# A change to a kernel

A Trainium2 kernel in raw Bass. Each change is traced through the code before it is run; then its result is given, and at the end why.

## The inputs

From the reference program:

~~~python
D_MODEL = 2048
BATCH = 1
SEQ = 256
DEPTH = 2
PLE_DIM = 256
D_FF = 4 * D_MODEL
NORM_EPS = 1e-6
ROPE_THETA = 500000.0
ROPE_FRACTION = 4
QBLK = 128
A_WIDTH = D_MODEL // 2
A_DV = 128
A_HEADS = A_WIDTH // A_DV
A_DC = A_DV // 2
A_IN = 3 * A_WIDTH
DIFF_SUBLN_EPS = 1e-5
B_WIDTH = D_MODEL // 2
B_HEAD = 64
B_HEADS = B_WIDTH // B_HEAD
DECAY_LORA = max(32, int(round(1.8 * D_MODEL ** 0.5 / 32)) * 32)
AAA_LORA = max(32, int(round(1.8 * D_MODEL ** 0.5 / 32)) * 32)
GATE_LORA = max(32, int(round(0.6 * D_MODEL ** 0.8 / 32)) * 32)
B_IN = 3 * B_WIDTH + DECAY_LORA + AAA_LORA + GATE_LORA
LNX_EPS = 64e-5
AB_IN = A_IN + B_IN
C_HEADS = 16
C_HEAD_DIM = D_MODEL // C_HEADS
C_KV_HEADS = 4
C_REP = C_HEADS // C_KV_HEADS
C_WIDTH = C_HEADS * C_HEAD_DIM
IDX_HEADS = 16
IDX_DIM = 64
TOPK_MAX = 256
LN_EPS = 1e-6
C_IN = C_WIDTH + 2 * C_KV_HEADS * C_HEAD_DIM + IDX_HEADS * IDX_DIM + IDX_DIM + IDX_HEADS
kernel_name = 'hybrid_diffattn_rwkv7_dsa_block'
~~~

The reference program's inputs, by name, type and shape:

~~~text
x: float32 [1, 256, 2048]
p: float32 [2, 1, 256, 256]
positions: int32 [1, 256]
mix_pre_g: float32 [2, 2048]
mix_post_g: float32 [2, 2048]
mlp_pre_g: float32 [2, 2048]
mlp_post_g: float32 [2, 2048]
w_mlp_up: float32 [2, 2048, 8192]
w_mlp_down: float32 [2, 8192, 2048]
w_ple_proj: float32 [2, 256, 2048]
w_ple_gate: float32 [2, 2048, 2048]
ple_post_g: float32 [2, 2048]
ab_w_in: float32 [1, 2048, 6592]
ab_w_out: float32 [1, 2048, 2048]
diff_lq1: float32 [1, 64]
diff_lk1: float32 [1, 64]
diff_lq2: float32 [1, 64]
diff_lk2: float32 [1, 64]
diff_subln_g: float32 [1, 128]
rwkv_mu: float32 [1, 3520]
rwkv_w0: float32 [1, 1024]
rwkv_w2: float32 [1, 96, 1024]
rwkv_a0: float32 [1, 1024]
rwkv_a2: float32 [1, 96, 1024]
rwkv_g2: float32 [1, 256, 1024]
rwkv_k_k: float32 [1, 1024]
rwkv_k_a: float32 [1, 1024]
rwkv_r_k: float32 [1, 16, 64]
rwkv_lnx_g: float32 [1, 1024]
rwkv_lnx_b: float32 [1, 1024]
c_w_in: float32 [1, 2048, 4176]
c_w_out: float32 [1, 2048, 2048]
idx_k_g: float32 [1, 64]
idx_k_b: float32 [1, 64]
~~~

## The kernel

This version passes the check below. Parts that the changes do not touch are left out, as marked.

~~~python
from contextlib import ExitStack, contextmanager
import math
import numpy as np
import concourse.bass as bass
from concourse import mybir
F32 = mybir.dt.float32
F32R = mybir.dt.float32r
BF16 = mybir.dt.bfloat16
I32 = mybir.dt.int32
ALU = mybir.AluOpType
ACT = mybir.ActivationFunctionType
AX = mybir.AxisListType
P = 128
T = 256
TT = T // P
D = 2048
# ... lines 17 to 19 left out
AW = 1024
BW = 1024
A_HEADS, A_DV, A_DC = 8, 128, 64
B_HEADS, BH = 16, 64
LW, LA, LG = 96, 96, 256
B_IN = 3 * BW + LW + LA + LG
A_IN = 3 * AW
# ... lines 27 to 36 left out
W = 512
# ... lines 38 to 40 left out
def plan_slabs(plan):
    base, s = {}, 0
# ... lines 43 to 51 left out
        self.eng, self.sem, self.n, self.extra = eng, sem, 0, 0
# ... lines 53 to 63 left out
def build(nc, A, plan=FULL):
    base = plan_slabs(plan)
    ctx = ExitStack()
    sems = {}
    def sem(name):
        if name not in sems:
            sems[name] = ctx.enter_context(nc.semaphore(name))
        return sems[name]
# ... lines 72 to 74 left out
    def at(name, shape, dt, kb):
        size = int(np.prod(shape[1:])) * (2 if dt == BF16 else 4)
        assert kb * KB + size <= arena_bytes, name
        return nc.alloc_sbuf_tensor_at(name, shape, dt, offset=int(origin + kb * KB))
    psum = ctx.enter_context(nc.psum_tensor("psum", [P, 8 * 512], F32))
    bank = [psum[:, i * 512:(i + 1) * 512] for i in range(8)]
# ... lines 81 to 87 left out
    m_su = at("m_su", [P, P], F32, 112.5)
    m_ui = at("m_ui", [P, P], F32, 113)
# ... lines 90 to 114 left out
    za = at("za", [P, TT, A_IN], F32, 120)
# ... lines 116 to 123 left out
    cau3 = at("cau3", [P, 3 * P], F32, 194.5)
    rt = at("rt", [P, 4, 64], F32, 196)
    lqk = at("lqk", [P, 4, A_DC], F32, 197)
# ... lines 127 to 151 stand in the diff
    bon = at("bon", [P, TT, B_HEADS], F32, 118)
    nrm = at("nrm", [P, TT, B_HEADS], F32, 118.125)
    WL = at("WL", [P, 8, 4], F32, 118.25)
    XT = [[at(f"{n}T{tt}", [P, 8, P], F32, (80 + 4 * i, (124, 128, 136, 140)[i])[tt])
           for i, n in enumerate(("A", "B", "K", "R"))] for tt in range(TT)]
    tmp_set = [[at(f"{n}{s}", [P, 4, P], F32, 96 + 2 * i + 8 * s) for i, n in
                enumerate(("MT", "Ti", "Y1"))] for s in range(2)]
    NT = at("NT", [P, 16, P], F32, 16)
# ... lines 160 to 167 stand in the diff
        v = w.rearrange("(Q q k p) n -> Q q p k n", q=4, k=4, p=P)
        return [v[Q, q] for q in range(4)]
    order = []
    for st_ in plan:
        order += {"ab": ["ab_in", "ab_out"], "c": ["c_in", "c_out"]}.get(st_, [st_])
    width = lambda st: C_W if st == "c_in" else W
    nxt = {a: (order[i + 1] if i + 1 < len(order) else None) for i, a in enumerate(order)}
    prv = {a: (order[i - 1] if i else None) for i, a in enumerate(order)}
    read_out = {"ab_in": ("ev_ab_in", 1, 12), "ab_out": ("m_sq", 2, 3), "c_in": ("ev_c_in", 1, 8),
# ... lines 177 to 190 left out
        before = order[:order.index(st)] if st in order else order
        return sem(kind), sum(counts[kind](a) for a in before) + v
    landed = [sem(f"landed{q}") for q in range(4)]
    hi_ready, lo_ready = sem("hi_ready"), sem("lo_ready")
    mm_used = sem("mm_used")
    def load_slab(sp, s, w, col, n, first=False):
        for q in range(4):
            if not first:
                sp.wait_ge(lo_ready, 4 * s - 3 + q)
            sp.dma_start(raw[:, q, :, 0:n], w[q][:, :, bass.ds(col, n)]).then_inc(landed[q], 16)
    def split_hi(act, s, q, n=W, fresh=False):
        act.wait_ge(landed[q], 16 * (s + 1))
        if not fresh:
            act.wait_ge(mm_used, 4 * s + q - 1)
        act.activation(whi[:, q % 2, :, 0:n], raw[:, q, :, 0:n], ACT.Copy).then_inc(hi_ready, 1)
    def split_lo(dve, s, q, n=W):
        dve.wait_ge(hi_ready, 4 * s + q + 1)
        dve.tensor_tensor(wlo[:, q % 2, :, 0:n], raw[:, q, :, 0:n], whi[:, q % 2, :, 0:n].bitcast(F32),
                          ALU.subtract).then_inc(lo_ready, 1)
    def mm_slab(pe, s, par_, n=W, free=None, before=None, lhs=(uTh, uTl)):
        if free:
            pe.wait_ge(*free)
        for q in range(4):
            if before:
                before(q)
            pe.wait_ge(lo_ready, 4 * s + q + 1)
# ... lines 217 to 225 left out
            last.then_inc(mm_used, 1)
# ... lines 227 to 302 left out
    def rsqrt(dve, link, x):
        n = x.free_size()
        y, t = nwt[:, 0, 0:n], nwt[:, 1, 0:n]
        link(dve.tensor_scalar(y.bitcast(I32), x.bitcast(I32), 1, None, ALU.logical_shift_right))
        link(dve.tensor_scalar(y.bitcast(I32), y.bitcast(I32), -1.0, float(0x5F3759DF), ALU.mult, ALU.add))
        for i in range(3):
            link(dve.tensor_tensor(t, y, y, ALU.mult))
            link(dve.scalar_tensor_tensor(out=t, in0=t, scalar=-0.5, in1=x, op0=ALU.mult, op1=ALU.mult))
            last = dve.scalar_tensor_tensor(out=y if i < 2 else x, in0=t, scalar=1.5, in1=y, op0=ALU.add,
                                            op1=ALU.mult)
            if i < 2:
                link(last)
        return last
# ... lines 316 to 324 left out
        for tt in range(TT):
# ... lines 326 to 362 left out
    def pool_setup(pool):
        n = [0]
        def link(ins):
            ins.then_inc(chain, 1)
            n[0] += 1
            pool.wait_ge(chain, n[0])
# ... lines 369 to 401 left out
        with nc.allow_non_contiguous_dma(reason="256 positions"):
            pool.dma_start(posi[:], A["positions"][0].rearrange("(t p) -> p t", p=P)).then_inc(sem("pos_in"), 16)
    def act_setup(act):
        act.wait_ge(sem("gpre_T"), 1)
        act.activation(gpre[:], bank[7][:, 0:4 * KT], ACT.Copy).then_inc(sem("gpre_ready"), 1)
# ... lines 407 to 412 left out
    def step(fn, eng, s, st, nn, done, n=None, mid=None, skip=False):
# ... lines 414 to 471 left out
    def mlp_act(act, l, Q):
        st = f"mlp{l}"
        first = isinstance(Q, int)
        for r in range(8):
            s, j, par_ = base[st] + 8 * Q + r, r % 4, (base[st] + r) % 2
            def relu():
                act.wait_ge(mm_used, 4 * s + 4)
                if first and r == 0:
                    act.wait_ge(*mark("rstd", st, 1))
                for tt in range(TT):
                    last = act.activation(hid[:, j % 2, tt, :], bank[2 * par_ + tt][:], ACT.Relu,
                                          scale=rstd_h[:, tt:tt + 1])
# ... lines 484 to 495 left out
    def mlp_dve(dve, l, Q):
        st = f"mlp{l}"
        first = isinstance(Q, int)
        for r in range(8):
# ... lines 500 to 506 left out
            def add():
                dve.wait_ge(mm_used, 4 * s + 4)
# ... lines 509 to 536 left out
    def ple_act(act, l):
        st = f"ple{l}"
        act.wait_ge(*mark("pT_mm", st, 1))
        act.activation(pT[:], bank[7][:], ACT.Copy).then_inc(sem("pT"), 1)
        act_first(act, st, base[st], W, None)
        for j in range(4):
            s = base[st] + j
            def sigmoid():
                act.wait_ge(mm_used, 4 * s + 4)
# ... lines 546 to 565 left out
    def out_act(act, st, fresh=False):
# ... lines 567 to 570 left out
        for j in range(4):
            s = base[st] + j
            def keep():
                act.wait_ge(mm_used, 4 * s + 4)
# ... lines 575 to 596 left out
    def tr_pe(pe, name, groups, banks, first_waits=()):
        for w in first_waits:
            pe.wait_ge(*w)
        for g, items in enumerate(groups):
            if g >= len(banks):
                o = g - len(banks)
                pe.wait_ge(sem(f"{name}_out{o % 2}"), o // 2 + 1)
            for i, x in enumerate(items):
                rows = x.shape[1]
                last = pe.transpose(bank[banks[g % len(banks)]][0:rows, i * P:(i + 1) * P], x, ident[:])
            last.then_inc(sem(f"{name}_tr"), 1)
# ... lines 608 to 622 left out
    def trig_dve(dve, link):
# ... lines 624 to 627 left out
        for tt in range(TT):
# ... lines 629 to 640 left out
        link(dve.scalar_tensor_tensor(out=kq, in0=ang, scalar=-1.0, in1=ang, op0=ALU.mult, op1=ALU.max))
        dve.tensor_scalar(cosT[:], kq, -1.0, math.pi / 2, ALU.mult, ALU.add).then_inc(sem("angles"), 1)
# ... lines 643 to 658 left out
    N_AB = len(ab_slabs)
    R0 = 6
    H0 = 4
    def ab_in_pe(pe):
        st, b = "ab_in", base["ab_in"]
        ev = sem("ev_ab_in")
        for i, (_, _, n) in enumerate(ab_slabs):
# ... lines 666 to 668 left out
            def before(q):
                hd = i - H0
                if q == 0 and 1 <= hd <= A_HEADS:
                    head_weights_pe(pe, hd - 1)
                if q == 0 and 0 <= hd < A_HEADS:
                    head_transposes_pe(pe, hd)
                if q == 1 and 1 <= hd <= A_HEADS:
                    head_values_pe(pe, hd - 1)
                if q == 2 and 0 <= hd < A_HEADS:
# ... lines 678 to 683 stand in the diff
        prologue(split_hi, act, st)
        act_first(act, st, b, W, GAIN[st], h_squares(act, st))
        trig_act(act)
        act.wait_ge(sem("lam_sums"), 1)
        act.activation(lam[:, 0:2], lam[:, 0:2], ACT.Exp).then_inc(sem("lam_exp"), 1)
        act.wait_ge(*mark("rstd", st, 1))
        for i, (dst, col, n) in enumerate(ab_slabs):
            s, hd = b + i, i - H0
            if i:
                split_hi(act, s, 2, n)
# ... lines 694 to 699 stand in the diff
                nn = ab_slabs[i + 1][2]
                split_hi(act, s + 1, 0, nn)
                if i - 10 in range(TT):
                    lora_out_act(act, i - 10)
                split_hi(act, s + 1, 1, nn)
            act.wait_ge(mm_used, 4 * s + 4)
            for tt in range(TT):
                last = act.activation(dst[:, tt, col:col + n], bank[2 * (s % 2) + tt][:, 0:n], ACT.Copy,
                                      scale=rstd_h[:, tt:tt + 1])
# ... lines 709 to 713 left out
            if i == 8:
                act.wait_ge(sem("mixed"), 1)
                x = zb[:, :, 3 * BW:3 * BW + LW]
                act.activation(x, x, ACT.Tanh).then_inc(sem("lora_act"), 1)
                x = zb[:, :, 3 * BW + LW + LA:B_IN]
                act.activation(x, x, ACT.Sigmoid).then_inc(sem("lora_act"), 1)
    def ab_in_pool(pool):
        for i, n in enumerate(("diff_lq1", "diff_lk1", "diff_lq2", "diff_lk2")):
            pool.dma_start(lqk[:, i, :], A[n][0].partition_broadcast(P)).then_inc(sem("attn_in"), 16)
        pool.wait_ge(*mark("h_sq", "ab_in", 8))
        pool.dma_start(subg[:], A["diff_subln_g"][0].partition_broadcast(P)).then_inc(sem("subg_in"), 16)
        pool.wait_ge(sem("consts"), N_CONSTS)
# ... lines 726 to 731 stand in the diff
            slot, c = i % 2, slice(col, col + n)
            done = sem(f"shifted{slot}")
            pool.dma_start(mu[:, slot, 0:n], A["rwkv_mu"][0, c].partition_broadcast(P)).then_inc(done, 16)
# ... lines 735 to 740 stand in the diff
        dve.wait_ge(sem(f"shifted{slot}"), 48 * (i // 2 + 1))
        dve.wait_ge(sem("zero_row"), i + 1)
        z, d = zb[:, :, col:col + n], zprev[:, slot, :, 0:n]
        link(dve.tensor_tensor(d, d, z, ALU.subtract))
        link(dve.tensor_tensor(d, d, mu[:, slot, 0:n].unsqueeze(1).broadcast_to([P, TT, n]), ALU.mult))
        dve.tensor_tensor(z, z, d, ALU.add).then_inc(sem("mixed"), 1)
# ... lines 747 to 756 left out
    def ab_in_dve(dve, link):
# ... lines 758 to 772 left out
        for i, (_, _, n) in enumerate(ab_slabs):
            s, hd = b + i, i - H0
            if i:
# ... lines 776 to 779 left out
                if 0 <= hd < A_HEADS:
                    head_weights_dve(dve, link, hd)
            if i + 1 < N_AB:
                nn = ab_slabs[i + 1][2]
                split_lo(dve, s + 1, 0, nn)
                split_lo(dve, s + 1, 1, nn)
            if i in (2, 5):
# ... lines 787 to 792 stand in the diff
        pe.wait_ge(sem("roped"), hd // 4 + 1)
        if hd:
            pe.wait_ge(sem("qkT"), hd)
        for w in range(2):
            for tt in range(TT):
                last = pe.transpose(bank[4][:, (2 * w + tt) * P:(2 * w + tt + 1) * P],
                                    za[:, tt, w * AW + hd * P:w * AW + (hd + 1) * P], ident[:])
        last.then_inc(sem("qk_tr"), 1)
    def head_transposes_act(act, hd):
        act.wait_ge(sem("qk_tr"), hd + 1)
        act.activation(qkT[:], bank[4], ACT.Copy).then_inc(sem("qkT"), 1)
    def head_scores_pe(pe, hd):
        pe.wait_ge(sem("qkT"), hd + 1)
        if hd:
            pe.wait_ge(sem("a_masked"), hd)
            pe.wait_ge(sem("a_y"), hd)
        for tt, cols, _ in PARTS3:
# ... lines 810 to 823 left out
        for tt, cols, _ in PARTS3:
# ... lines 825 to 827 left out
    def head_exp_act(act, hd):
        act.wait_ge(sem("a_max"), hd + 1)
        if hd:
            act.wait_ge(sem("a_weights"), hd)
        for tt, cols, _ in PARTS3:
# ... lines 833 to 836 left out
    def head_weights_dve(dve, link, hd):
        dve.wait_ge(sem("a_exp"), 4 * hd + 4)
        if hd:
            dve.wait_ge(sem("a_wT_tr"), hd)
# ... lines 841 to 843 left out
        for tt, cols, _ in PARTS3:
# ... lines 845 to 850 left out
        last.then_inc(sem("a_weights"), 1)
    def head_weights_pe(pe, hd):
        pe.wait_ge(sem("a_weights"), hd + 1)
        if hd:
            pe.wait_ge(sem("a_wT"), hd)
        if hd + H0 - 10 in range(TT):
            pe.wait_ge(sem("lora_T"), hd + H0 - 9)
        for k in range(3):
            last = pe.transpose(bank[7][:, k * P:(k + 1) * P], at_[:, k * P:(k + 1) * P], ident[:])
        last.then_inc(sem("a_wT_tr"), 1)
    def head_weights_act(act, hd):
        act.wait_ge(sem("a_wT_tr"), hd + 1)
        act.activation(atT[:], bank[7][:, 0:3 * P], ACT.Copy).then_inc(sem("a_wT"), 1)
    def head_values_pe(pe, hd):
        pe.wait_ge(sem("a_wT"), hd + 1)
        for tt, _, n in PARTS3:
# ... lines 867 to 869 left out
        last.then_inc(sem("a_pv"), 1)
    def head_out_act(act, hd):
        act.wait_ge(sem("a_pv"), hd + 1)
        act.activation(za[:, :, hd * P:(hd + 1) * P], bank[5][:, 0:T], ACT.Copy).then_inc(sem("a_y"), 1)
    y_heads = za[:, :, 0:AW].rearrange("p t (h d) -> p t h d", d=A_DV)
    def subln_dve(dve, link):
        dve.wait_ge(sem("a_sq"), 1)
        link(dve.tensor_reduce(r16[:].rearrange("p (t h) -> p t h", t=TT),
                               asq[:].rearrange("p t (h d) -> p t h d", d=A_DV), AX.X, ALU.add))
        link(dve.tensor_scalar(r16[:], r16[:], 1.0 / A_DV, SUBLN_EPS, ALU.mult, ALU.add))
        link(rsqrt(dve, link, r16[:]))
# ... lines 881 to 887 stand in the diff
        pool.wait_ge(sem("subg_in"), 16)
        for tt in range(TT):
            pool.tensor_tensor(y_heads[:, tt], y_heads[:, tt],
                               r16[:, tt * 8:tt * 8 + 8].unsqueeze(2).broadcast_to([P, 8, A_DV]),
                               ALU.mult).then_inc(sem("ya_scaled"), 1)
            pool.wait_ge(sem("ya_scaled"), tt + 1)
            pool.tensor_tensor(y_heads[:, tt], y_heads[:, tt], subg[:].unsqueeze(1).broadcast_to([P, 8, A_DV]),
                               ALU.mult).then_inc(sem("ya_done"), 1)
    lora_cuts = (0, LW, LW + LA, LW + LA + P, LW + LA + 2 * P)
    def lora_transposes_pe(pe, tt):
        pe.wait_ge(sem("lora_act"), 2)
        pe.wait_ge(sem("a_wT"), 10 + tt - H0)
        for j in range(4):
            x = zb[:, tt, 3 * BW + lora_cuts[j]:3 * BW + lora_cuts[j + 1]]
            last = pe.transpose(bank[7][0:lora_cuts[j + 1] - lora_cuts[j], j * P:(j + 1) * P], x, ident[:])
        last.then_inc(sem("lora_tr"), 1)
    def lora_out_act(act, tt):
        act.wait_ge(sem("lora_tr"), tt + 1)
        t = slice(tt * P, (tt + 1) * P)
# ... lines 907 to 919 stand in the diff
        return [[x_src[i][:, tt, (4 * g + p) * P:(4 * g + p + 1) * P] for p in range(4)]
                for i in range(4) for g in range(2)]
    x_outs = [[(XT[tt][i][:, 4 * g:4 * g + 4, :], P, 0, 512) for i in range(4) for g in range(2)] for tt in range(TT)]
    slot_of = lambda hd: ((hd // 8) * 2 + hd % 2) * 4 + (hd // 2) % 4
    def halves(x, b, k):
        return x.rearrange("p (j c) -> p j c", c=2 * b)[:, :, k * b:(k + 1) * b]
# ... lines 926 to 952 stand in the diff
        pool.wait_ge(sem("lnx_in"), 32)
# ... lines 954 to 959 stand in the diff
                    MT, Ti, Y1 = tmp_set[s]
                    pool.wait_ge(sem(f"dv{s}"), DV * rd + 1)
                    T_ = TTi[:, 4 * g:4 * g + 4, :]
# ... lines 963 to 1012 stand in the diff
            for gp in range(2):
                rd = 2 * tt + gp
                if gp == 1:
                    for s in range(2):
                        pe.wait_ge(sem(f"dv{s}"), DV * rd)
                        pe.wait_ge(sem(f"y1c{s}"), 5 * rd)
                plan_ = ((BT, AT, 0), (AT, BT, 1), (KT_, AT, 2), (BT, RT, 3))
                for s in range(2):
                    r = slice(64 * s, 64 * s + 64)
# ... lines 1022 to 1026 left out
                for s in range(2):
                    r = slice(64 * s, 64 * s + 64)
                    pe.wait_ge(sem(f"dv{s}"), DV * rd + 2)
# ... lines 1030 to 1033 left out
                for li in range(1, 6):
                    for s in range(2):
                        MT, Ti, Y1 = tmp_set[s]
                        pe.wait_ge(sem(f"dv{s}"), DV * rd + (2 if li == 1 else 5 + 2 * (li - 1)))
# ... lines 1038 to 1041 left out
                    for s in range(2):
                        g = 2 * gp + s
                        MT, Ti, Y1 = tmp_set[s]
                        pe.wait_ge(sem(f"y1c{s}"), 5 * rd + li)
                        if li == 1:
                            pe.wait_ge(sem(f"tt{s}"), rd + 1)
                            pe.wait_ge(sem(f"dv{s}"), DV * rd + 4)
# ... lines 1049 to 1060 left out
            pe.wait_ge(sem("st_zero"), 1)
            for half in range(2):
# ... lines 1063 to 1096 left out
                if c < 3:
                    for p in range(8):
                        if p % 4 == 0:
                            pe.wait_ge(sem(f"u_out{p // 4}"), c + 1)
                        cc = slice(p * P, (p + 1) * P)
                        last = pe.matmul(pair(6, p), av[rows, tt, cc], Us[rows, cc], start=False, stop=(p % 4 == 3))
# ... lines 1103 to 1106 left out
                        pe.wait_ge(sem(f"u_out{e}"), c + 1)
                for hd in range(16):
                    last = pe.matmul(head(4, hd), PT[rows, slot_of(hd), rows],
# ... lines 1110 to 1128 stand in the diff
            for half in range(2):
                c = 2 * tt + half
                rows = slice(64 * half, 64 * half + 64)
                act.wait_ge(sem("x_mm"), 2 * c + 1)
                act.activation(Xs[rows, 0:512], bank[0][rows, :], ACT.Copy).then_inc(sem("x_out0"), 1)
                act.wait_ge(sem("u_mm"), 2 * c + 1)
                act.activation(Us[rows, 0:512], bank[2][rows, :], ACT.Copy).then_inc(sem("u_out0"), 1)
# ... lines 1136 to 1179 stand in the diff
        for tt in range(TT):
            for gp in range(2):
                rd = 2 * tt + gp
                bc = lambda x: x.unsqueeze(1).broadcast_to([P, 4, P])
                b4 = lambda i: bank[i].rearrange("p (i t) -> p i t", i=4)
                for s in range(2):
                    MT, Ti, Y1 = tmp_set[s]
                    dv = sem(f"dv{s}")
                    dve.wait_ge(sem(f"mats{s}"), 5 * rd + 1)
                    if rd:
                        dve.wait_ge(sem(f"tt{s}"), rd)
                    dve.tensor_tensor(MT[:], b4(4 * s), bc(m_su[:]), ALU.mult).then_inc(dv, 1)
                    dve.wait_ge(sem(f"mats{s}"), 5 * rd + 2)
                    link(dve.tensor_tensor(Ti[:], b4(4 * s + 1), bc(m_lvt[:, 0, :]), ALU.mult))
                    dve.tensor_tensor(Ti[:], Ti[:], bc(ident[:]), ALU.add).then_inc(dv, 1)
                for s in range(2):
# ... lines 1196 to 1198 left out
                    dve.wait_ge(sem(f"mats{s}"), 5 * rd + 4)
                    dve.tensor_tensor(NT[:, sl, :], b4(4 * s + 2), bc(m_su[:]), ALU.mult).then_inc(dv, 1)
                    dve.tensor_tensor(PT[:, sl, :], b4(4 * s + 3), bc(m_ui[:]), ALU.mult).then_inc(dv, 1)
                    dve.wait_ge(sem(f"mats{s}"), 5 * rd + 5)
                    dve.tensor_tensor(QT[:, sl, :], b4(4 * s + 1), bc(m_ui[:]), ALU.mult).then_inc(dv, 1)
                for li in range(1, 6):
                    for s in range(2):
                        dve.wait_ge(sem(f"y1_{s}"), 5 * rd + li)
# ... lines 1207 to 1209 left out
                    for s in range(2):
                        g = 2 * gp + s
                        MT, Ti, Y1 = tmp_set[s]
                        dv, T_ = sem(f"dv{s}"), halves(TTi[:, 4 * g:4 * g + 4, :].rearrange("p i t -> p (i t)"), 1 << li, 1)
                        if li < 5:
                            dve.wait_ge(sem(f"dl{s}"), DL * rd + 2 * li)
                            x = halves(flat(Ti), 1 << li, 0)
                            dve.tensor_tensor(x, x, halves(bank[4 * s + 2], 1 << li, 0), ALU.add).then_inc(dv, 1)
                        else:
                            dve.wait_ge(sem(f"dl{s}"), DL * rd + 9)
# ... lines 1220 to 1225 stand in the diff
                dve.wait_ge(sem("x_mm"), 2 * c + 2)
                dve.tensor_copy(Xs[rows, 512:1024], bank[1][rows, :]).then_inc(sem("x_out1"), 1)
                dve.wait_ge(sem("u_mm"), 2 * c + 2)
                dve.tensor_copy(Us[rows, 512:1024], bank[3][rows, :]).then_inc(sem("u_out1"), 1)
                for g in range(2 if c < 3 else 0):
                    dve.wait_ge(sem("s_mm"), 2 * c + 1 + g)
                    for e in range(2):
                        hs = slice(64 * e, 64 * e + 64)
# ... lines 1234 to 1237 left out
        for tt in range(TT):
            dve.wait_ge(sem("y_out"), 2 * tt + 2)
            y, s = rv[:, tt, :], nrm[:, tt, :]
            y3, sq = y.rearrange("p (h c) -> p h c", c=BH), Xs[:].rearrange("p (h c) -> p h c", c=BH)
            over = s.unsqueeze(2).broadcast_to([P, B_HEADS, BH])
            link(dve.tensor_reduce(s, y3, AX.X, ALU.add))
            link(dve.tensor_scalar(s, s, -1.0 / BH, None, ALU.mult))
            link(dve.tensor_tensor(y3, y3, over, ALU.add))
            link(dve.tensor_tensor(sq, y3, y3, ALU.mult))
            link(dve.tensor_reduce(s, sq, AX.X, ALU.add))
            link(dve.tensor_scalar(s, s, 1.0 / BH, LNX_EPS, ALU.mult, ALU.add))
# ... lines 1249 to 1255 stand in the diff
    C4 = C3 + IDX_H * IDX_D
    C5 = C4 + IDX_D
# ... lines 1258 to 1293 left out
    def c_in_act(act):
# ... lines 1295 to 1297 left out
        def keep(i, par_):
            def f():
                act.wait_ge(mm_used, 4 * (b + i) + 4)
                for tt in range(TT):
                    last = act.activation(zc[:, tt, bass.ds(i * C_W, C_W)], bank[2 * par_ + tt][:, 0:C_W], ACT.Copy,
                                          scale=rstd_h[:, tt:tt + 1])
# ... lines 1304 to 1320 left out
    def c_pool(pool):
        pool.wait_ge(mm_used, 4 * (base["c_in"] + 9))
        for i, n in enumerate(("idx_k_g", "idx_k_b")):
            pool.dma_start(ikg[:, i, :], A[n][0].partition_broadcast(P)).then_inc(sem("ikg_in"), 16)
    def c_pe(pe):
        tr_pe(pe, "qi", qi_groups, QB, [(sem("qi_roped"), 1)])
        tr_all(pe, "qi", 5)
        for i, (tt, hp) in enumerate(c_units):
# ... lines 1329 to 1336 left out
        tr_pe(pe, "qc", c_groups, QB, [(sem("qc_roped"), 1)])
# ... lines 1338 to 1375 left out
        for i, (tt, hp) in enumerate(c_units):
# ... lines 1377 to 1403 left out
    def c_dve(dve, link):
        dve.wait_ge(sem("ev_c_in"), 9)
        dve.wait_ge(mm_used, 4 * (base["c_in"] + 9))
# ... lines 1407 to 1422 left out
        for tt in range(TT):
# ... lines 1424 to 1429 left out
        for tt in range(TT):
# ... lines 1431 to 1436 left out
        for i, (tt, hp) in enumerate(c_units):
# ... lines 1438 to 1448 left out
        for tt in range(TT):
# ... lines 1450 to 1497 left out
    def _(sp):
        sp.dma_start(h[:], A["x"][0].rearrange("(t p) d -> p t d", p=P)).then_inc(sem("x_in"), 16)
        for st in order:
# ... lines 1501 to 1524 left out
            else:
                if st == "ab_out":
                    sp.wait_ge(sem("gated_y"), 8)
                for j in range(4):
                    load_slab(sp, b + j, w_chunks(mats[st], 0), j * W, W)
        for tt in range(TT):
            sp.wait_ge(*mark("h_ready", "end", 8))
            sp.dma_start(A["out"][0][tt * P:(tt + 1) * P, :], h[:, tt, :]).then_inc(sem("stored"), 16)
        sp.wait_ge(sem("stored"), 32)
    @block.gpsimd
    def _(pool):
        pool_setup(pool)
        for st in order:
# ... lines 1538 to 1550 left out
            if not st.endswith("_in"):
# ... lines 1552 to 1554 left out
                pool.dma_start(gpost[:], g.partition_broadcast(P)).then_inc(sem("gpost"), 16)
    @block.scalar
    def _(act):
# ... lines 1558 to 1579 left out
    def _(dve):
        link = Link(dve, sem("dve_chain"))
# ... lines 1582 to 1604 left out
    def _(pe):
# ... lines 1606 to 1625 left out
def kernel(**inputs):
# ... lines 1627 to 1629 left out
    arrays, A = {}, {}
    for name, a in inputs.items():
        a = np.ascontiguousarray(a)
        arrays[f"in_{name}"] = a
        A[name] = nc.dram_tensor(f"in_{name}", a.shape, mybir.dt.from_np(a.dtype), kind="ExternalInput").ap()
    A["out"] = nc.dram_tensor("out_0", (1, T, D), F32, kind="ExternalOutput").ap()
# ... lines 1636 to 1638 left out
~~~

## The check

Each version is built for the chip and then run in the instruction-level simulator with its race detector on. The run must end, and the outputs must be finite and agree with the reference within bounds. A version can fail by a data race, a semaphore race, a deadlock, NaN or inf, wrong values, a read of memory that it has not written, or a refusal by the build. The simulator fills memory that was never written with NaN and refuses most reads of bytes that still belong to an earlier tile.

## Change 1, to the kernel above

~~~diff
--- before.py
+++ after.py
@@ -127,25 +127,26 @@
     mx = at("mx", [P, 4, 4], F32, 198)
     subg = at("subg", [P, A_DV], F32, 118.5)
     r16 = at("r16", [P, 16], F32, 118.4375)
-    asq = at("asq", [P, TT, AW], F32, 104)
+    asq = at("asq", [P, TT, AW], F32, 64)
     posi = at("posi", [P, TT], I32, 120)
     posf = at("posf", [P, TT], F32, 120.125)
     freq = at("freq", [P, 24], F32, 120.25)
     angle = at("angle", [P, 96], F32, 120.5)
-    lw = at("lw", [P, TT, BW], F32, 171.5)
-    av = at("av", [P, TT, BW], F32, 179.5)
-    gv = at("gv", [P, TT, BW], F32, 187.5)
-    kkv = at("kkv", [P, TT, BW], F32, 195.5)
+    lw = at("lw", [P, TT, BW], F32, 183.5)
+    av = at("av", [P, TT, BW], F32, 191.5)
+    gv = [at(f"gv{tt}", [P, BW], F32, (179.5, 199.5)[tt]) for tt in range(TT)]
+    kkv = at("kkv", [P, TT, BW], F32, 171.5)
+    kk0 = za[:, :, AW:3 * AW].rearrange("p t (f c) -> p t f c", f=2)[:, :, :, 0:W]
+    p_kk = at("p_kk", [P, BW], F32, 199.5)
+    kk_sq = at("kk_sq", [P, BW], F32, 199.5)
     w2 = at("w2", [P, BW], F32, 48)
     a2 = at("a2", [P, BW], F32, 52)
     g2 = at("g2", [P, 2, BW], F32, 56)
-    p_w0 = at("p_w0", [P, BW], F32, 64)
-    p_a0 = at("p_a0", [P, BW], F32, 68)
-    p_kk = at("p_kk", [P, BW], F32, 72)
-    p_ka = at("p_ka", [P, BW], F32, 76)
+    p_ka = at("p_ka", [P, BW], F32, 72)
+    p_rk = at("p_rk", [P, BW], F32, 76)
     lnx_g = at("lnx_g", [P, BW], F32, 48)
     lnx_b = at("lnx_b", [P, BW], F32, 52)
-    p_rk = at("p_rk", [P, BW], F32, 56)
+    rkr = at("rkr", [P, TT, BW], F32, 56)
     loraT = at("loraT", [P, 4, T], F32, 203.5)
     ex1 = at("ex1", [P, TT, BW], F32, 80)
     ex2 = at("ex2", [P, TT, BW], F32, 88)
@@ -160,8 +161,8 @@
     PT = at("PT", [P, 16, P], F32, 24)
     QT = at("QT", [P, 16, P], F32, 32)
     TTi = at("TTi", [P, 16, P], F32, 40)
-    Xs = at("Xs", [P, BW], F32, 171.5)
-    Us = at("Us", [P, BW], F32, 175.5)
+    Xs = at("Xs", [P, BW], F32, 183.5)
+    Us = at("Us", [P, BW], F32, 187.5)
     ST = at("ST", [P, 8, P], F32, 203.5)
     GAIN = {"ab_in": 0, "c_in": 1, "mlp0": 2, "mlp1": 3}
     def w_chunks(w, Q):
@@ -678,6 +679,8 @@
                     head_scores_pe(pe, hd)
                 if q == 3 and i - 10 in range(TT):
                     lora_transposes_pe(pe, i - 10)
+                if q == 2 and i == N_AB - 1:
+                    lora_pe(pe, 0)
             mm_slab(pe, b + i, (b + i) % 2, n, (ev, i - 1) if i > 1 else free_of(st, 1), before)
     def ab_in_act(act):
         st, b = "ab_in", base["ab_in"]
@@ -694,6 +697,8 @@
                 if 1 <= hd <= A_HEADS:
                     head_out_act(act, hd - 1)
                 split_hi(act, s, 3, n)
+                if i == N_AB - 1:
+                    sigmoid_act(act, 0)
                 if 0 <= hd < A_HEADS:
                     head_exp_act(act, hd)
             if i + 1 < N_AB:
@@ -726,6 +731,10 @@
         pool.tensor_copy(cau3[:, 0:P], causal[:, P:T]).then_inc(sem("mask_in"), 1)
         pool.tensor_copy(cau3[:, P:3 * P], causal[:]).then_inc(sem("mask_in"), 1)
         for i, (_, col, n) in enumerate(ab_slabs[R0:]):
+            if i == 4:
+                kk_pool(pool)
+            if i == N_AB - 1 - R0:
+                lora_params_pool(pool)
             pool.wait_ge(sem("ev_ab_in"), R0 + i + 1)
             if i >= 2:
                 pool.wait_ge(sem("mixed"), i - 1)
@@ -735,6 +744,53 @@
             pool.memset(zprev[0:1, slot, 0, :], 0.0).then_inc(sem("zero_row"), 1)
             pool.dma_start(zprev[1:P, slot, :, 0:n], zb[0:P - 1, :, c]).then_inc(done, 16)
             pool.dma_start(zprev[0:1, slot, 1:2, 0:n], zb[P - 1:P, 0:1, c]).then_inc(done, 16)
+            if i == 4:
+                kk_norm_pool(pool)
+    def kk_pool(pool):
+        pool.dma_start(p_kk[:], A["rwkv_k_k"][0].partition_broadcast(P)).then_inc(sem("kk_in"), 16)
+        pool.wait_ge(sem("mixed"), 3)
+        pool.wait_ge(sem("a_pv"), 4)
+        pool.wait_ge(sem("kk_in"), 16)
+        pool.tensor_tensor(kk0, kv.rearrange("p t (f c) -> p t f c", f=2),
+                           p_kk[:].rearrange("p (f c) -> p f c", f=2).unsqueeze(1).broadcast_to([P, TT, 2, W]),
+                           ALU.mult).then_inc(sem("kk"), 1)
+        pool.wait_ge(sem("kk"), 1)
+        for tt in range(TT):
+            if tt:
+                pool.wait_ge(sem("kk_sum"), 1)
+            pool.tensor_tensor(kk_sq[:].rearrange("p (f c) -> p f c", f=2), kk0[:, tt], kk0[:, tt],
+                               ALU.mult).then_inc(sem("kk"), 1)
+    def kk_sum_dve(dve, tt):
+        dve.wait_ge(sem("kk"), 2 + tt)
+        dve.tensor_reduce(nrm[:, tt, :], kk_sq[:].rearrange("p (h c) -> p h c", c=BH), AX.X,
+                          ALU.add).then_inc(sem("kk_sum"), 1)
+    def kk_norm_dve(dve, link):
+        dve.wait_ge(sem("kk_sum"), 2)
+        n32 = nrm[:].rearrange("p t h -> p (t h)")
+        link(dve.tensor_scalar(n32, n32, 1e-24, None, ALU.max))
+        rsqrt(dve, link, n32).then_inc(sem("kk_norm"), 1)
+    def kk_norm_pool(pool):
+        pool.wait_ge(sem("kk_norm"), 1)
+        for tt in range(TT):
+            for f in range(2):
+                x = kk0[:, tt, f].rearrange("p (h c) -> p h c", c=BH)
+                pool.tensor_tensor(x, x, nrm[:, tt, 8 * f:8 * f + 8].unsqueeze(2).broadcast_to([P, 8, BH]),
+                                   ALU.mult).then_inc(sem("kk"), 1)
+    def lora_params_pool(pool):
+        last_lo = 4 * (base["ab_in"] + N_AB - 1)
+        done = sem("lora_in")
+        pool.wait_ge(sem("kk"), 7)
+        pool.memset(loraT[LW:LW + 1, 0:2, :], 1.0).then_inc(sem("ones"), 1)
+        pool.wait_ge(lo_ready, last_lo + 1)
+        for dst, w, b in ((w2, "rwkv_w2", "rwkv_w0"), (a2, "rwkv_a2", "rwkv_a0")):
+            pool.dma_start(dst[0:LW, :], A[w][0]).then_inc(done, 16)
+            pool.dma_start(dst[LW:LW + 1, :], A[b][0].unsqueeze(0)).then_inc(done, 16)
+        pool.wait_ge(lo_ready, last_lo + 2)
+        pool.dma_start(g2[:], A["rwkv_g2"][0].rearrange("(k p) n -> p k n", p=P)).then_inc(sem("g2_in"), 16)
+        pool.wait_ge(lo_ready, last_lo + 4)
+        pool.dma_start(p_ka[:], A["rwkv_k_a"][0].partition_broadcast(P)).then_inc(sem("ka_in"), 16)
+        pool.dma_start(p_rk[:], A["rwkv_r_k"][0].rearrange("h c -> (h c)").partition_broadcast(P))\
+            .then_inc(sem("rk_in"), 16)
     def mix_dve(dve, link, i):
         _, col, n = ab_slabs[R0 + i]
         slot = i % 2
@@ -787,6 +843,10 @@
                 rope_heads_dve(dve, link, i // 3)
             if i > R0:
                 mix_dve(dve, link, i - R0 - 1)
+            if i == 10:
+                kk_sum_dve(dve, 0)
+                kk_sum_dve(dve, 1)
+                kk_norm_dve(dve, link)
         mix_dve(dve, link, N_AB - R0 - 1)
     PARTS3 = ((0, slice(0, P), 1), (1, slice(P, 3 * P), 2))
     def head_transposes_pe(pe, hd):
@@ -881,7 +941,6 @@
         dve.tensor_scalar(r16[:], r16[:], 1.0 - LAMBDA_INIT, None, ALU.mult).then_inc(sem("a_rms"), 1)
     def subln_square_pool(pool):
         pool.wait_ge(sem("a_y"), A_HEADS)
-        pool.wait_ge(mm_used, 4 * (base["ab_in"] + N_AB))
         pool.tensor_tensor(asq[:], za[:, :, 0:AW], za[:, :, 0:AW], ALU.mult).then_inc(sem("a_sq"), 1)
     def subln_pool(pool):
         pool.wait_ge(sem("a_rms"), 1)
@@ -907,13 +966,35 @@
         b2 = bank[7].rearrange("p (j t) -> p j t", j=4)
         act.activation(loraT[0:LW, 0:2, t], b2[0:LW, 0:2, :], ACT.Copy)
         act.activation(loraT[:, 2:4, t], b2[:, 2:4, :], ACT.Copy).then_inc(sem("lora_T"), 1)
+    def lora_pe(pe, w):
+        if w == 0:
+            pe.wait_ge(sem("lora_in"), 64)
+            pe.wait_ge(sem("ones"), 1)
+            pe.wait_ge(sem("lora_T"), 2)
+            pe.wait_ge(sem("a_wT"), A_HEADS)
+            pe.wait_ge(sem("a_y"), A_HEADS)
+        else:
+            pe.wait_ge(sem("rw_sig"), 2)
+        for tt in range(TT):
+            for hf in range(2):
+                last = pe.matmul(bank[4 + 2 * tt + hf], loraT[0:LW + 1, w, tt * P:(tt + 1) * P],
+                                 (w2, a2)[w][0:LW + 1, hf * 512:(hf + 1) * 512], start=True, stop=True)
+            last.then_inc(sem("lora_mm"), 1)
+    def sigmoid_act(act, w):
+        for tt in range(TT):
+            act.wait_ge(sem("lora_mm"), 2 * w + tt + 1)
+            if w + tt == 0:
+                act.wait_ge(sem("a_weights"), A_HEADS)
+                act.wait_ge(sem("a_pv"), A_HEADS)
+            act.activation((lw, av)[w][:, tt, :], psum[:, (4 + 2 * tt) * 512:(6 + 2 * tt) * 512],
+                           ACT.Sigmoid).then_inc(sem("rw_sig"), 1)
     t1 = at("t1", [P, TT, BW], F32, 96)
+    ex3 = at("ex3", [P, TT, BW], F32, 104)
     rv, kv, vv = (zb[:, :, i * BW:(i + 1) * BW] for i in range(3))
     heads4 = lambda x: x.rearrange("p t (h c) -> p t h c", c=BH)
     over_t = lambda x: x[:].unsqueeze(1).broadcast_to([P, TT, BW])
     over_c = lambda x: x[:].unsqueeze(3).broadcast_to([P, TT, B_HEADS, BH])
-    jobs = [(w, tt, hf) for w in range(3) for tt in range(TT) for hf in range(2)]
-    g2v = at("g2v", [P, TT, BW], F32, 195.5)
+    g2v = at("g2v", [P, TT, BW], F32, 171.5)
     XB = (4, 5, 6, 7)
     x_src = (kkv[:], av[:], kv, rv)
     def x_groups(tt):
@@ -926,27 +1007,22 @@
     flat = lambda x: x[:].rearrange("p i t -> p (i t)")
     DV, DL = 14, 9
     def rwkv_pool(pool):
-        last_lo = 4 * (base["ab_in"] + N_AB - 1)
-        done = sem("lora_in")
-        pool.wait_ge(lo_ready, last_lo + 1)
-        pool.dma_start(w2[0:LW, :], A["rwkv_w2"][0]).then_inc(done, 16)
-        pool.dma_start(a2[0:LA, :], A["rwkv_a2"][0]).then_inc(done, 16)
-        pool.wait_ge(lo_ready, last_lo + 2)
-        pool.dma_start(g2[:], A["rwkv_g2"][0].rearrange("(k p) n -> p k n", p=P)).then_inc(done, 16)
-        pool.wait_ge(lo_ready, last_lo + 4)
-        for dst, n in ((p_w0, "rwkv_w0"), (p_a0, "rwkv_a0"), (p_kk, "rwkv_k_k"), (p_ka, "rwkv_k_a")):
-            pool.dma_start(dst[:], A[n][0].partition_broadcast(P)).then_inc(done, 16)
         subln_square_pool(pool)
-        pool.wait_ge(sem("lora_mm"), 12)
         pool.memset(ST[:], 0.0).then_inc(sem("st_zero"), 1)
-        pool.dma_start(p_rk[:], A["rwkv_r_k"][0].rearrange("h c -> (h c)").partition_broadcast(P))\
-            .then_inc(sem("rk_in"), 16)
+        pool.wait_ge(sem("rw_b"), 1)
+        pool.wait_ge(sem("ex"), 2)
+        pool.tensor_tensor(av[:], av[:], ex2[:], ALU.mult).then_inc(sem("rw_x"), 1)
+        pool.wait_ge(sem("rw_a"), 2)
+        for s in range(2):
+            pool.memset(tmp_set[s][2][:], 0.0).then_inc(sem("y1_zero"), 1)
+        pool.wait_ge(sem("rw_gm"), 4)
         pool.dma_start(lnx_g[:], A["rwkv_lnx_g"][0].partition_broadcast(P)).then_inc(sem("lnx_in"), 16)
         pool.dma_start(lnx_b[:], A["rwkv_lnx_b"][0].partition_broadcast(P)).then_inc(sem("lnx_in"), 16)
-        pool.wait_ge(sem("rw_prev"), 1)
-        pool.wait_ge(sem("a_rms"), 1)
-        for s in range(2):
-            pool.memset(tmp_set[s][2][:], 0.0).then_inc(sem("y1_zero"), 1)
+        pool.wait_ge(sem("rw_rk"), 2)
+        pool.wait_ge(sem("rk_in"), 16)
+        pool.tensor_tensor(rkr[:], rv, kv, ALU.mult).then_inc(sem("bonus"), 1)
+        pool.wait_ge(sem("bonus"), 1)
+        pool.tensor_tensor(rkr[:], rkr[:], over_t(p_rk), ALU.mult).then_inc(sem("bonus"), 1)
         pool.wait_ge(sem("rw_g"), 4)
         tr_all(pool, "x0", 8)
         tr_all(pool, "x1", 8)
@@ -954,6 +1030,8 @@
         for tt in range(TT):
             for gp in range(2):
                 rd = 2 * tt + gp
+                if rd == 1:
+                    pool.wait_ge(sem("bon"), 1)
                 bc = lambda x: x.unsqueeze(1).broadcast_to([P, 4, P])
                 for s in range(2):
                     g = 2 * gp + s
@@ -963,50 +1041,50 @@
                     pool.tensor_tensor(T_, MT[:], bc(m_l1[:]), ALU.mult).then_inc(sem("tt_m"), 1)
                     pool.wait_ge(sem("tt_m"), 2 * rd + s + 1)
                     pool.tensor_tensor(T_, T_, bc(ident[:]), ALU.add).then_inc(sem(f"tt{s}"), 1)
-                if tt == 0:
-                    g = gv[:, gp, :]
-                    o, v = g2v[:, gp, :], vv[:, gp, :].rearrange("p (h c) -> p h c", c=BH)
+                if rd in (1, 2):
+                    t = rd - 1
+                    g = gv[t][:]
+                    o, v = g2v[:, t, :], vv[:, t, :].rearrange("p (h c) -> p h c", c=BH)
                     o3 = o.rearrange("p (h c) -> p h c", c=BH)
-                    pool.tensor_tensor(o3, v, bon[:, gp, :].unsqueeze(2).broadcast_to([P, B_HEADS, BH]),
+                    pool.tensor_tensor(o3, v, bon[:, t, :].unsqueeze(2).broadcast_to([P, B_HEADS, BH]),
                                        ALU.mult).then_inc(sem("gated_y"), 1)
-                    pool.wait_ge(sem("gated_y"), 4 * gp + 1)
+                    pool.wait_ge(sem("gated_y"), 4 * t + 1)
                     pool.tensor_tensor(o, o, lnx_b[:], ALU.add).then_inc(sem("gated_y"), 1)
-                    pool.wait_ge(sem("gated_y"), 4 * gp + 2)
+                    pool.wait_ge(sem("gated_y"), 4 * t + 2)
                     pool.tensor_tensor(o, o, g, ALU.mult).then_inc(sem("gated_y"), 1)
-                    pool.wait_ge(sem("gated_y"), 4 * gp + 3)
+                    pool.wait_ge(sem("gated_y"), 4 * t + 3)
                     pool.tensor_tensor(g, g, lnx_g[:], ALU.mult).then_inc(sem("gated_y"), 1)
         subln_pool(pool)
     def rwkv_pe(pe):
-        pe.wait_ge(sem("lora_T"), 2)
+        lora_pe(pe, 1)
         pe.wait_ge(sem("ev_ab_in"), N_AB)
-        pe.wait_ge(sem("a_y"), A_HEADS)
-        pe.wait_ge(sem("lora_in"), 112)
-        for n, (w, tt, hf) in enumerate(jobs):
-            if n >= 4:
-                pe.wait_ge(sem("rw_sum"), n - 3)
-            o, c, t = bank[2 + n % 4][:], slice(hf * 512, hf * 512 + 512), slice(tt * P, (tt + 1) * P)
-            if w < 2:
-                last = pe.matmul(o, loraT[0:LW, w, t], (w2, a2)[w][0:LW, c], start=True, stop=True)
-            else:
-                pe.matmul(o, loraT[:, 2, t], g2[:, 0, c], start=True, stop=False)
-                last = pe.matmul(o, loraT[:, 3, t], g2[:, 1, c], start=False, stop=True)
-            last.then_inc(sem("lora_mm"), 1)
-        pe.wait_ge(sem("rw_g"), 4)
-        pe.wait_ge(sem("rw_lw"), 1)
-        for tt in range(TT):
-            for hf in range(2):
-                pe.matmul(bank[2 * tt + hf][:], m_ui[:], lw[:, tt, hf * 512:(hf + 1) * 512], start=True, stop=True)
+        for mask, b0 in ((m_ui, 0), (m_su, 4)):
+            if b0:
+                pe.wait_ge(sem("rw_sig"), 4)
+            for tt in range(TT):
+                for hf in range(2):
+                    last = pe.matmul(bank[b0 + 2 * tt + hf], mask[:], lw[:, tt, hf * 512:(hf + 1) * 512], start=True, stop=True)
+            last.then_inc(sem("cum"), 1)
+        pe.wait_ge(sem("ex"), 3)
         for p in range(8):
             for tt in range(TT):
-                last = pe.matmul(bank[6][:, 4 * p + 2 * tt:4 * p + 2 * tt + 2], lw[:, tt, p * P:(p + 1) * P],
+                last = pe.matmul(bank[4][:, 4 * p + 2 * tt:4 * p + 2 * tt + 2], lw[:, tt, p * P:(p + 1) * P],
                                  m_ui[:, CH - 1:P:CH], start=True, stop=True)
         last.then_inc(sem("cum"), 1)
-        tr_pe(pe, "x0", x_groups(0), XB, [(sem("rw_x"), 4), (sem("ex"), 3), (sem("rw_prev"), 1)])
+        pe.wait_ge(sem("g2_in"), 16)
+        for tt in range(TT):
+            for hf in range(2):
+                o, c, t = bank[2 * tt + hf], slice(hf * 512, hf * 512 + 512), slice(tt * P, (tt + 1) * P)
+                pe.matmul(o, loraT[:, 2, t], g2[:, 0, c], start=True, stop=False)
+                pe.matmul(o, loraT[:, 3, t], g2[:, 1, c], start=False, stop=True).then_inc(sem("rw_gm"), 1)
+        tr_pe(pe, "x0", x_groups(0), XB, [(sem("rw_x"), 1), (sem("rw_rk"), 2), (sem("rw_a"), 2), (sem("ex"), 4)])
         tr_all(pe, "x0", 8)
         tr_pe(pe, "x1", x_groups(1), XB)
         tr_all(pe, "x1", 8)
         for tt in range(TT):
             AT, BT, KT_, RT = XT[tt]
+            if tt == 0:
+                pe.wait_ge(sem("rw_g"), 2)
             if tt == 1:
                 pe.wait_ge(sem("y_out"), 2)
                 pe.wait_ge(sem("st_upd"), 4)
@@ -1110,19 +1188,18 @@
                                      Us[rows, hd * BH:(hd + 1) * BH], start=False, stop=(hd % 8 == 7))
                 last.then_inc(sem("y_mm"), 1)
     def rwkv_act(act):
-        for w, x in enumerate((lw, av)):
-            act.wait_ge(sem("rw_sum"), 4 * w + 4)
-            act.activation(x[:], x[:], ACT.Sigmoid).then_inc(sem("rw_sig"), 1)
-        for n in range(8, 12):
-            _, tt, hf = jobs[n]
-            act.wait_ge(sem("lora_mm"), n + 1)
-            act.activation(gv[:, tt, hf * 512:(hf + 1) * 512], bank[2 + n % 4][:], ACT.Copy).then_inc(sem("rw_g"), 1)
+        sigmoid_act(act, 1)
+        dec = -math.exp(-0.5)
         act.wait_ge(sem("cum"), 1)
-        act.activation(ex1[:], psum[:, 0:4 * 512], ACT.Exp).then_inc(sem("ex"), 1)
-        act.activation(ex2[:], psum[:, 0:4 * 512], ACT.Exp, scale=-1.0).then_inc(sem("ex"), 1)
-        act.activation(WL[:], bank[6][:, 0:32], ACT.Exp).then_inc(sem("ex"), 1)
-        act.wait_ge(sem("rw_prev"), 1)
-        act.activation(lw[:], lw[:], ACT.Exp).then_inc(sem("ex"), 1)
+        act.activation(ex1[:], psum[:, 0:4 * 512], ACT.Exp, scale=dec).then_inc(sem("ex"), 1)
+        act.activation(ex2[:], psum[:, 0:4 * 512], ACT.Exp, scale=-dec).then_inc(sem("ex"), 1)
+        act.wait_ge(sem("cum"), 2)
+        act.activation(ex3[:], psum[:, 4 * 512:8 * 512], ACT.Exp, scale=dec).then_inc(sem("ex"), 1)
+        act.wait_ge(sem("cum"), 3)
+        act.activation(WL[:], bank[4][:, 0:32], ACT.Exp, scale=dec).then_inc(sem("ex"), 1)
+        for tt in range(TT):
+            act.wait_ge(sem("rw_gm"), 2 * tt + 2)
+            act.activation(gv[tt][:], psum[:, 2 * tt * 512:(2 * tt + 2) * 512], ACT.Copy).then_inc(sem("rw_g"), 1)
         tr_out(act, "x0", x_outs[0], XB, 0)
         tr_out(act, "x1", x_outs[1], XB, 0)
         for tt in range(TT):
@@ -1136,44 +1213,24 @@
                 act.wait_ge(sem("y_mm"), c + 1)
                 act.activation(zb[rows, tt, 0:BW], psum[rows, 4 * 512:6 * 512], ACT.Copy).then_inc(sem("y_out"), 1)
     def rwkv_dve(dve, link):
-        dve.wait_ge(sem("mixed"), N_AB - R0)
-        dve.wait_ge(sem("a_wT_tr"), A_HEADS)
-        for n in range(8):
-            w, tt, hf = jobs[n]
-            c = slice(hf * 512, (hf + 1) * 512)
-            dve.wait_ge(sem("lora_mm"), n + 1)
-            dve.tensor_tensor((lw, av)[w][:, tt, c], bank[2 + n % 4][:], (p_w0, p_a0)[w][:, c],
-                              ALU.add).then_inc(sem("rw_sum"), 1)
-        dve.wait_ge(sem("rw_sig"), 1)
-        dve.tensor_scalar(lw[:], lw[:], -math.exp(-0.5), None, ALU.mult).then_inc(sem("rw_lw"), 1)
-        link(dve.tensor_tensor(kkv[:], kv, over_t(p_kk), ALU.mult))
-        link(dve.tensor_tensor(t1[:], kkv[:], kkv[:], ALU.mult))
-        n32 = nrm[:].rearrange("p t h -> p (t h)")
-        link(dve.tensor_reduce(nrm[:], heads4(t1[:]), AX.X, ALU.add))
-        link(dve.tensor_scalar(n32, n32, 1e-24, None, ALU.max))
-        link(rsqrt(dve, link, n32))
-        link(dve.tensor_tensor(heads4(kkv[:]), heads4(kkv[:]), over_c(nrm), ALU.mult))
-        dve.wait_ge(sem("rw_sig"), 2)
-        link(dve.tensor_scalar(t1[:], av[:], -1.0, None, ALU.add))
-        link(dve.tensor_tensor(t1[:], t1[:], over_t(p_ka), ALU.mult))
+        dve.wait_ge(sem("rw_sig"), 4)
+        dve.wait_ge(sem("ka_in"), 16)
+        dve.wait_ge(mm_used, 4 * (base["ab_in"] + N_AB))
+        link(dve.scalar_tensor_tensor(out=t1[:], in0=av[:], scalar=-1.0, in1=over_t(p_ka), op0=ALU.add, op1=ALU.mult))
         link(dve.scalar_tensor_tensor(out=kv, in0=t1[:], scalar=1.0, in1=kv, op0=ALU.add, op1=ALU.mult))
-        dve.tensor_tensor(av[:], kkv[:], av[:], ALU.mult).then_inc(sem("rw_b"), 1)
-        dve.wait_ge(sem("rw_b"), 1)
-        link(dve.tensor_tensor(t1[:], rv, kv, ALU.mult))
-        dve.wait_ge(sem("rk_in"), 16)
-        link(dve.tensor_tensor(t1[:], t1[:], over_t(p_rk), ALU.mult))
-        link(dve.tensor_reduce(bon[:], heads4(t1[:]), AX.X, ALU.add))
+        dve.wait_ge(sem("kk"), 7)
+        a4 = lambda x: x[:].rearrange("p t (f c) -> p t f c", f=2)
+        dve.tensor_tensor(a4(av), kk0, a4(av), ALU.mult).then_inc(sem("rw_b"), 1)
+        dve.wait_ge(sem("ex"), 2)
+        dve.tensor_tensor(rv, rv, ex1[:], ALU.mult).then_inc(sem("rw_rk"), 1)
+        dve.tensor_tensor(kv, kv, ex2[:], ALU.mult).then_inc(sem("rw_rk"), 1)
         dve.wait_ge(sem("ex"), 3)
-        dve.tensor_tensor(lw[:], psum[:, 0:2048].rearrange("p (t n) -> p t n", t=TT), lw[:],
-                          ALU.subtract).then_inc(sem("rw_prev"), 1)
-        dve.tensor_tensor(rv, rv, ex1[:], ALU.mult).then_inc(sem("rw_x"), 1)
-        dve.tensor_tensor(kv, kv, ex2[:], ALU.mult).then_inc(sem("rw_x"), 1)
-        dve.tensor_tensor(av[:], av[:], ex2[:], ALU.mult).then_inc(sem("rw_x"), 1)
-        dve.wait_ge(sem("ex"), 4)
-        dve.scalar_tensor_tensor(out=kkv[:], in0=kkv[:], scalar=-1.0, in1=lw[:], op0=ALU.mult,
-                                 op1=ALU.mult).then_inc(sem("rw_x"), 1)
-        subln_dve(dve, link)
-        dve.wait_ge(sem("rw_x"), 4)
+        for tt in range(TT):
+            dve.scalar_tensor_tensor(out=a4(kkv)[:, tt], in0=kk0[:, tt], scalar=-1.0, in1=a4(ex3)[:, tt],
+                                     op0=ALU.mult, op1=ALU.mult).then_inc(sem("rw_a"), 1)
+        dve.wait_ge(sem("rw_rk"), 2)
+        dve.wait_ge(sem("rw_a"), 2)
+        dve.wait_ge(sem("rw_x"), 1)
         tr_out(dve, "x0", x_outs[0], XB, 1)
         tr_out(dve, "x1", x_outs[1], XB, 1)
         dve.wait_ge(sem("y1_zero"), 2)
@@ -1220,6 +1277,11 @@
                         dve.scalar_tensor_tensor(out=T_, in0=halves(bank[4 * s + 3], 1 << li, 1),
                                                  scalar=first_half[:, li:li + 1], in1=T_, op0=ALU.mult,
                                                  op1=ALU.add).then_inc(dv, 1)
+                if rd == 0:
+                    dve.wait_ge(sem("bonus"), 2)
+                    dve.tensor_reduce(bon[:], heads4(rkr[:]), AX.X, ALU.add).then_inc(sem("bon"), 1)
+                if rd == 2:
+                    subln_dve(dve, link)
             for half in range(2):
                 c = 2 * tt + half
                 rows = slice(64 * half, 64 * half + 64)
@@ -1249,7 +1311,7 @@
             link(rsqrt(dve, link, s))
             link(dve.tensor_tensor(y3, y3, over, ALU.mult))
             dve.wait_ge(sem("gated_y"), 4 * tt + 4)
-            link(dve.tensor_tensor(y, y, gv[:, tt, :], ALU.mult))
+            link(dve.tensor_tensor(y, y, gv[tt][:], ALU.mult))
             dve.tensor_tensor(y, y, g2v[:, tt, :], ALU.add).then_inc(sem("yb_done"), 1)
     C1, C2 = C_HEADS * C_HD, C_HEADS * C_HD + C_KV * C_HD
     C3 = C2 + C_KV * C_HD
~~~

### Trace

**Step 1. Hunks in order.**
- Buffers: `asq` 104→64 KB. `lw` 183.5, `av` 191.5, `kkv` 171.5. `gv` becomes two tiles at 179.5 and 199.5. New `kk0` (a view of `za`), `p_kk` and `kk_sq` (both 199.5), `p_rk` 76, `rkr` 56. `p_w0`, `p_a0` removed.
- `Xs`, `Us` to 183.5 and 187.5.
- `ab_in_pe`, `ab_in_act`: `lora_pe(pe, 0)` and `sigmoid_act(act, 0)` in the last slab; banks 4-7; `lora_mm`, `rw_sig`.
- `ab_in_pool`: `kk_pool`, `kk_norm_pool`, `lora_params_pool`; semaphores `kk`, `kk_in`, `ones`, `lora_in`, `g2_in`, `ka_in`, `rk_in`.
- `ab_in_dve`: `kk_sum_dve`, `kk_norm_dve` at i == 10.
- `subln_square_pool` loses its `mm_used` wait.
- New `lora_pe`, `sigmoid_act`, `ex3`; `g2v` to 171.5; `jobs` removed.
- `rwkv_pool` rewritten in part: `rw_x`, `y1_zero`, `bonus`; gating moved to rounds 1 and 2.
- `rwkv_pe`: `cum`, `rw_gm`. `rwkv_act`: `ex`, `rw_g`. `rwkv_dve`: `rw_b`, `rw_rk`, `rw_a`, `bon`; `subln_dve` at rd == 2. The final product reads `gv[tt]`.

**Step 2. The bias row.** Does K = 97 read anything unwritten? `loraT[0:LW, 0:2, t]` comes from `lora_out_act`, and row 96 from `pool.memset(loraT[LW:LW + 1, 0:2, :], 1.0)`. For `w2` and `a2`, rows 0-95 and row 96 come from four DMAs of 16 each. `pe.wait_ge(sem("lora_in"), 64)`, `ones` 1 and `lora_T` 2 cover all three sources.

**Step 3. Can the last slab block itself?** `ab_slabs` is partly unseen; 6 A slabs and 7 B slabs (6×512 plus 448) would give N_AB = 13. At i = 12, PE stops at q == 2 for `a_y` 8. PE issued head 7's values at q == 1, and ACT runs `head_out_act(act, 7)` before `split_hi(act, s, 3, n)`, so `a_y` reaches 8. The pool's `lora_params_pool` needs `kk` 7: one product, two squares and four scalings give 1 + 2 + 4 = 7. It needs `lo_ready` only at last_lo+1 before the four `lora_in` DMAs, and DVE supplies that in iteration 11. No cycle there.

**Step 4. `kk_pool` in the A region.** `kk0` covers `za` columns 1024-1535 and 2048-2559, the keys and values of heads 0-3. `a_pv` 4 says head 3's values matmul is done, and its scores came earlier. `kk_sq` overwrites `p_kk`, but only after `kk` 1. DVE's `kk_sum_dve(dve, 0)` needs `kk` 2, and pool's second square needs `kk_sum` 1: alternate, no cycle. Whether `mixed` 3 covers both k slabs depends on the left-out `ab_slabs` order, so that stays open.

**Step 5. PSUM reuse.** `lora_pe(pe, 1)` rewrites banks 4-7 after `rw_sig` 2, when both first sigmoids have read them. The `m_su` products enter banks 4-7 after `rw_sig` 4. The WL matmuls enter bank 4 after `ex` 3, which is `ex3`'s read. The gate matmuls reuse banks 0-3, whose readers `ex1` and `ex2` are also behind `ex` 3 on the in-order ACT. Transposes enter banks 4-7 after `ex` 4. The mats reuse banks 0-3 after `pe.wait_ge(sem("rw_g"), 2)`. Each reuse has a named wait.

**Step 6. Decay arithmetic.** The factor -exp(-0.5) left `lw` and returned as `scale=dec` in each Exp, `scale=-dec` for `ex2`. The Trainium skill says ACTIVATE computes func(scale·in + bias), so exp(dec·cum) equals the former value. `ex3` takes the strict mask, replacing cum minus lw, provided `m_su`, whose fill is left out, matches `m_ui` without its diagonal.

**Step 7. Counts of `rw_g`.** The old ACT loop `for n in range(8, 12)` incremented `rw_g` four times, once per half bank group. The new loop is:

`for tt in range(TT):` … `act.activation(gv[tt][:], ...).then_inc(sem("rw_g"), 1)`

With TT = 2: trip tt = 0 waits `rw_gm` 2 and sets `rw_g` to 1; trip tt = 1 waits `rw_gm` 4 and sets it to 2. No trips remain. The PE wait was changed to 2. Was the pool's? The context line in `rwkv_pool`, after the `bonus` products, is still

`pool.wait_ge(sem("rw_g"), 4)`

The printed code contains no other increment of `rw_g`. The value stops at 2 and the wait asks for 4.

**Step 8. Consequences.** Does pool reach that line? Its earlier waits in `rwkv_pool` include `rw_b` 1, `ex` 2, `rw_a` 2, `rw_gm` 4, `rw_rk` 2 and `rk_in` 16, with producers DVE (1, 2, 2), ACT (at least 2), PE (4) and one DMA. All are satisfiable, so pool arrives and stays.

Pool then never performs `pool.tensor_tensor(T_, T_, bc(ident[:]), ALU.add).then_inc(sem(f"tt{s}"), 1)`. PE, round 0, li == 1, executes `pe.wait_ge(sem(f"tt{s}"), rd + 1)`, which is `tt0` ≥ 1 with the value 0. PE stops; DVE then lacks later `dl` counts. `gated_y` stays 0, so SP waits for ever at `sp.wait_ge(sem("gated_y"), 8)`. This holds on every schedule.

**Step 9. `asq` against the ab_out load.** The `lo_ready` waits put raw quarter 2 at about 64-72 KB, now `asq`'s place. SP loads after `gated_y` 8, reached by pool in round 2 after `dv` 29, while `subln_dve` reads `asq` after DVE's level loop of that round. Nothing printed orders that read before the load. That would be a data race, but the load lies behind `gated_y` 8, which step 8 shows is never reached.

**Step 10. `gv[0]` against the mixing scratch.** ACT writes 179.5-183.5 KB after `rw_gm` 2, and nothing on that chain waits for the final `mixed`. Should `mu` or `zprev` lie there, the last `mix_dve` would be unordered with the write. Their addresses are left out, so this remains only a possibility.

**Step 11. Weighing.** The certain fault is the pool wait for `rw_g` 4 against two increments. The `asq` overlap is real but masked by it, and the `gv[0]` overlap rests on unseen addresses. The forecast is that the run will not end: pool will stall before the first triangular-inverse round, and PE, DVE, ACT and SP will stall after it.

Verdict before the run: it deadlocks (chance of passing: 3 in 100).

### Result

The version failed with a data race.

~~~text
RaceCondition: Single-core race (core 0)
WRITE(ST_144) without proper synchronization with prior op READ(loraT_118) which is PE instruction #1407, but this WRITE is only synchronized with PE instructions through #1405.
Prior Instruction I-8055 :  PE Matmult out=[dt.float32@psum_set+2560:[[4096, 128], [1, 512]]] in=[dt.float32@a2_111_set+512:[[1024, 97], [1, 512]], dt.float32@loraT_118_set+256:[[1024, 97], [1, 128]]] start_tensor_calc=True stop_tensor_calc=True tile_size=(128, 128) tile_position=(0, 0)  update:S[lora_mm]++1
Current Instruction I-1326 :  PL Memset out=[dt.float32@ST_144_set:[[1024, 128], [1, 1024]]] mode=Const constant=0  update:S[st_zero]++1
~~~

## Trying a fix

`ST` and `loraT` both lie at 203.5 KB and take 4 KB each. The `ST` memset, I-1326 on the pool, is synchronized with PE only through #1405, while I-8055, PE #1407, reads `loraT` against `a2`. The change deleted `pool.wait_ge(sem("lora_mm"), 12)` before the memset, and the gate matmuls read `loraT` later still. A repair must put the memset behind `rw_gm` 4; waiting for `lora_mm` 4 would leave those gate reads open. Three related slips are mended. The pool asks `rw_g` for 4 of its 2 increments. SP reloads over `asq` (64 KB) without waiting for the reduction in `subln_dve`; `a_rms` supplies that. `gv[0]` likely covers mixing scratch, so ACT waits for the last `mixed` before writing it.

~~~diff
--- before.py
+++ after.py
@@ -1009,5 +1009,4 @@
     def rwkv_pool(pool):
         subln_square_pool(pool)
-        pool.memset(ST[:], 0.0).then_inc(sem("st_zero"), 1)
         pool.wait_ge(sem("rw_b"), 1)
         pool.wait_ge(sem("ex"), 2)
@@ -1017,4 +1016,5 @@
             pool.memset(tmp_set[s][2][:], 0.0).then_inc(sem("y1_zero"), 1)
         pool.wait_ge(sem("rw_gm"), 4)
+        pool.memset(ST[:], 0.0).then_inc(sem("st_zero"), 1)
         pool.dma_start(lnx_g[:], A["rwkv_lnx_g"][0].partition_broadcast(P)).then_inc(sem("lnx_in"), 16)
         pool.dma_start(lnx_b[:], A["rwkv_lnx_b"][0].partition_broadcast(P)).then_inc(sem("lnx_in"), 16)
@@ -1024,5 +1024,5 @@
         pool.wait_ge(sem("bonus"), 1)
         pool.tensor_tensor(rkr[:], rkr[:], over_t(p_rk), ALU.mult).then_inc(sem("bonus"), 1)
-        pool.wait_ge(sem("rw_g"), 4)
+        pool.wait_ge(sem("rw_g"), 2)
         tr_all(pool, "x0", 8)
         tr_all(pool, "x1", 8)
@@ -1198,4 +1198,5 @@
         act.wait_ge(sem("cum"), 3)
         act.activation(WL[:], bank[4][:, 0:32], ACT.Exp, scale=dec).then_inc(sem("ex"), 1)
+        act.wait_ge(sem("mixed"), N_AB - R0)
         for tt in range(TT):
             act.wait_ge(sem("rw_gm"), 2 * tt + 2)
@@ -1588,4 +1589,5 @@
                 if st == "ab_out":
                     sp.wait_ge(sem("gated_y"), 8)
+                    sp.wait_ge(sem("a_rms"), 1)
                 for j in range(4):
                     load_slab(sp, b + j, w_chunks(mats[st], 0), j * W, W)
~~~

The last `rw_gm` increment follows every matmul that reads `loraT` on PE, so the moved memset is ordered, and PE asks for `st_zero` only later. Waiting for `rw_g` 2 matches ACT's two increments. Neither `a_rms` nor the last `mixed` depends on the engine that now waits for it, so no cycle appears. The main risk is another overlap with a buffer whose address is left out, or a hidden difference in the reordered arithmetic. Chance of passing: 77 in 100.

The patched version passed the check.

The run confirms that the memset behind `rw_gm` 4 cures the race; the patched version was not run on a chip. It gives up zeroing `ST` early. No run tested the `rw_g`, `a_rms` or `mixed` hunks alone; the last two rest partly on left-out addresses and may add order. "Neither `a_rms` nor the last `mixed` depends on the engine" is too broad: both need earlier work of it, such as SP's loads. Neither needs work that the engine issues after the new wait, so there is still no cycle.

## Why change 1 failed

The rule is that an overwrite must be ordered after every read of the old bytes; the Trainium skill, in "Trainium Architecture — The Big Picture", calls unsynced concurrent access to the same memory a real hazard. Before the change, `lora_mm` 12 covered all twelve jobs, gate products included. The waits still in front of the memset, among them `a_y` and, in `ab_in_pool`, `ev_ab_in` up to the last slab, cover no read of the second product or of the gate products, which PE issues after that slab. A chip would be harmed too: engines run independently, so zeros could reach the `a2` or gate matmuls.

The trace in hindsight. No step visited the memset. Step 1 listed neither `ST` nor the removed `pool.wait_ge(sem("lora_mm"), 12)`. It also called `p_kk` and `p_rk` new, although the change only moves them, from 72 and 56 KB; this has no part in the fault. Step 2 asked only who wrote `loraT` before the read, not who overwrites it afterwards. Step 8 walked the pool's waits up to `rw_g` and passed over `pool.memset(ST[:], 0.0)`, which stands before all of them. The two declarations `loraT = at(..., 203.5)` and `ST = at(..., 203.5)`, with the deleted wait, showed the fault before the run.

The count in step 7 holds: two increments of `rw_g` against a wait for 4. Step 8's stall follows from the printed code but was not seen, since the race is met first; step 11 therefore ranked wrongly. The patched version asks for 2 instead. The overlaps of steps 9 and 10 were never reported by a run; the patched version adds a wait for each and was reported clean by the race detector.

To carry over. When a change deletes a wait that stood before a write to a fixed-address buffer, list every name whose bytes overlap that buffer and check that the order that remains still puts the write after every earlier access to them. Where one certain stall is found, still check the writes issued before it.
